# A change to a kernel

A Trainium2 kernel in raw Bass. Each change is traced through the code before it is run; then its result is given, and at the end why.

## The inputs

From the reference program:

~~~python
D_MODEL = 1024
BATCH = 1
SEQ = 512
DEPTH = 2
DEC_BATCH = 8
DEC_SEQ = 8
PAST_LEN = 256
PAGE_SIZE = 128
EPS = 1e-6
DN_HEADS = 4
DN_HEAD_DIM = 128
DN_WIDTH = DN_HEADS * DN_HEAD_DIM
CONV_WIDTH = 4
DN_CHUNK = 64
SWA_GROUPS = ((128, 1), (512, 4), (2048, 16))
N_SWA_GROUPS = len(SWA_GROUPS)
SWA_HEADS = 4
SWA_HEAD_DIM = 64
SWA_WIDTH = N_SWA_GROUPS * SWA_HEADS * SWA_HEAD_DIM
SWA_OUT = SWA_HEADS * SWA_HEAD_DIM
SWA_BLOCK = 128
ROPE_THETA = 10000.0
POOL_WINDOWS = (2, 4, 8, 16)
N_POOL_GROUPS = len(POOL_WINDOWS)
POOL_GROUP = 384
POOL_WIDTH = N_POOL_GROUPS * POOL_GROUP
POOL_BUF = max(POOL_WINDOWS) - 1
N_BRANCH = 3
IN_SIZES = (3 * DN_WIDTH, DN_WIDTH, DN_HEADS, DN_HEADS, 3 * SWA_WIDTH, POOL_WIDTH, N_BRANCH * D_MODEL)
IN_COLS = sum(IN_SIZES)
PEER_KEYS = 128
PEER_EXPERTS = PEER_KEYS * PEER_KEYS
PEER_HEADS = 8
PEER_TOPK = 16
PEER_DKEY = 256
PEER_BLOCK = 128
kernel_name = "hybrid_deltanet_dilated_pool_peer_step"
~~~

The reference program's inputs, by name, type and shape:

~~~text
x_prompt: float32 [1, 512, 1024]
x_sample: float32 [8, 8, 1024]
state_delta: float32 [2, 8, 4, 128, 128]
state_conv: float32 [2, 8, 3, 1536]
cache_win0: float32 [2, 8, 128, 2, 4, 64]
cache_win1: float32 [2, 8, 256, 2, 4, 64]
cache_win2: float32 [2, 8, 256, 2, 4, 64]
state_pool: float32 [2, 8, 15, 1536]
norm_mix: float32 [2, 1024]
w_in: float32 [2, 1024, 8968]
conv_w: float32 [2, 4, 1536]
a_log: float32 [2, 4]
dt_bias: float32 [2, 4]
dn_norm: float32 [2, 128]
w_pool: float32 [2, 4, 384, 384]
pool_scale: float32 [2, 1536]
w_branch: float32 [2, 2304, 1024]
w_out: float32 [2, 1024, 1024]
norm_ffn: float32 [2, 1024]
peer_query: float32 [2, 1024, 2048]
peer_subkeys: float32 [2, 2, 128, 128]
peer_up: float32 [2, 16384, 1024]
peer_down: float32 [2, 16384, 1024]
norm_final: float32 [1024]
~~~

## The kernel

This version passes the check below. Parts that the changes do not touch are left out, as marked.

~~~python
import itertools
import math
import numpy as np
from contextlib import ExitStack
import concourse.bass as bass
from concourse import mybir
F32 = mybir.dt.float32
U32 = mybir.dt.uint32
ALU = mybir.AluOpType
ACT = mybir.ActivationFunctionType
AX = mybir.AxisListType
D = 1024
DEPTH = 2
SEQ, NB, NT = 512, 8, 8
# ... lines 15 to 20 left out
SLOTS, SD = 4, 64
# ... lines 22 to 30 left out
KEYS, PH, TOPK = 128, 8, 16
EXPERTS = KEYS * KEYS
NQ = PH * 2
P = 128
TILES = 5
KT = D // P
NS = NB * NT
# ... lines 38 to 47 left out
_at = 0
# ... lines 49 to 102 left out
class Semaphores:
    def __init__(self, make, keep, mixing, experts):
# ... lines 105 to 107 left out
        self.map0 = make("map0")
        self.slab0 = make("slab0")
        self.slab1 = make("slab1")
        self.slab_free = make("slab_free")
        self.stored = mixing("stored")
        self.link_act = make("link_act")
        self.link_dve = make("link_dve")
# ... lines 115 to 119 left out
        self.act_a = make("act_a")
# ... lines 121 to 134 left out
        self.mean_in = make("mean_in")
        self.rooted = make("rooted")
        self.normed = make("normed")
        self.turned = make("turned")
# ... lines 139 to 144 stand in the diff
        self.dots_done = experts("dots_done")
        self.added = experts("added")
        self.next_gamma = experts("next_gamma")
        self.next_squared = experts("next_squared")
# ... lines 149 to 154 left out
        self.x_half = experts("x_half")
# ... lines 156 to 161 left out
        self.x_copied = experts("x_copied")
# ... lines 163 to 166 left out
        self.scored = experts("scored")
        self.far_scored = self.act_c
# ... lines 169 to 179 left out
        self.scored0 = experts("scored0")
# ... lines 181 to 214 left out
AT_MIX, AT_LATE, AT_WORK = 0, 8192, 16384
AT_OC = AT_WORK + 16384
class Room:
    def __init__(self, nc, at, end):
        self.nc, self.at, self.end = nc, at, end
    def __call__(self, name, shape, dt=F32):
        at = self.at
# ... lines 222 to 251 left out
    for first, last in g.runs[1 - g.turn]:
        pool.sem_clear(range(first, last + 1))
def clear_single(pool, runs):
    for first, last in runs:
        pool.sem_clear(range(first, last + 1))
IDENT_AT = CONST["ident"][0]
def opening(nc, g, t, places):
    s = g.s
    sb = places.inner.above()
# ... lines 261 to 265 left out
    with nc.Block() as block:
# ... lines 267 to 280 left out
        def _(act):
            act.dma_start(gam[:], t["norm_mix"][bass.ds(0, 1)].broadcast_to([P, D])).then_inc(s.loaded2, 16)
            act.dma_start(g.consts[:, known], t["consts"][:, known]).then_inc(s.loaded, 16)
            def turned(n):
                act.wait_ge(s.turned, n + 1)
                nc.scalar.copy(g.hT[:, 0:4, cols(n)], g.ps[:, 2 * (n % 2), :].rearrange("p (k c) -> p k c", k=4)[:, :, 0:ROWS[n]]
                               ).then_inc(s.act_a, 1)
# ... lines 288 to 321 left out
        def _(pe):
            pe.wait_ge(s.loaded, 16)
            for n in range(TILES):
                r = ROWS[n]
                pe.wait_ge(s.normed, n + 1)
                if n >= 2:
                    pe.wait_ge(s.act_a, n - 1)
# ... lines 329 to 342 left out
        last = nc.tensor.matmul(part_b(g, u), weights(k), rhs(k)[:, HALF:TOK], start=k == 0, stop=k == nk - 1)
# ... lines 344 to 352 left out
def load_slabs(sp, g, ring, sources, ahead=0):
    slab = (g.s.slab0, g.s.slab1)
    for i, src in enumerate(sources):
        if i < ahead:
            continue
        if i >= 2:
            sp.wait_ge(g.s.slab_free, i - 1)
        nk, w = src.shape[1], src.shape[2]
        sp.dma_start(ring[:, i % 2, 0:nk * w].rearrange("p (k c) -> p k c", k=nk), src).then_inc(slab[i % 2], 16)
def slab_ready(eng, g, i, ahead=0):
    if i >= ahead:
        eng.wait_ge((g.s.slab0, g.s.slab1)[i % 2], 16 * ((i - ahead) // 2 + 1))
# ... lines 365 to 372 left out
        sb = g.space(AT_LATE)
# ... lines 374 to 377 left out
        self.ring = self.inner("ring", [P, 2, 4096])
# ... lines 379 to 387 left out
def delta_in(nc, g, t, o, l, zT, cc, vecs, ab, heads, ring, slabs, sb):
# ... lines 389 to 394 left out
    with nc.Block() as block:
# ... lines 396 to 403 left out
        def _(pe):
            for u in range(16):
# ... lines 406 to 412 left out
                if u % 4 == 3:
                    pe.wait_ge(s.pe_a, u + 1)
                    pe.sem_inc(s.slab_free, 1)
                if u in (8, 9):
# ... lines 417 to 421 left out
                    for k in range(KT):
                        at = 32 * (k % 4)
# ... lines 424 to 430 left out
                        last = nc.tensor.matmul(g.ps[0:ROWS[n], 6, n * 8:n * 8 + 8], parts[:, cols(n)], table(g, "fold"), start=True, stop=True)
# ... lines 432 to 446 left out
        def _(act):
# ... lines 448 to 453 left out
            for u in range(16):
                act.wait_ge(s.pe_a, u + 1)
                if u < 12:
                    nc.scalar.copy(ext[:, u, CONV - 1:CONV - 1 + HALF], part_a(g, u)).then_inc(s.act_a, 1)
                else:
                    nc.scalar.activation(zT[:, u - 12, 0:HALF], part_a(g, u), ACT.Silu).then_inc(s.act_a, 1)
# ... lines 460 to 480 left out
        def _(dve):
            link = Link(dve, s.link_dve)
            def convolve(c):
                dve.wait_ge(s.act_a, c + 1)
# ... lines 485 to 491 left out
                nc.vector.tensor_scalar(out_p, ins_p(0), wt(0), None, ALU.mult).then_inc(s.link_dve, 1)
                link.n += 1
                link(nc.vector.tensor_scalar(out_s, ins_s(0), wt(0), None, ALU.mult))
                for w in range(1, CONV):
                    nc.vector.scalar_tensor_tensor(out=out_p, in0=ins_p(w), scalar=wt(w), in1=out_p, op0=ALU.mult,
                                                   op1=ALU.add).then_inc(s.link_dve, 1)
# ... lines 498 to 504 left out
            for u in range(16):
# ... lines 506 to 518 left out
                if 0 <= c < NORMED:
                    dve.wait_ge(s.pe_e, c + 1)
                    link(nc.vector.tensor_scalar(rn[:, c, 0:SEQ], g.ps[:, 7, :], EPS, None, ALU.add))
                    nc.vector.tensor_scalar(rn[:, c, SEQ:TOK], g.ps[:, 5, 0:NS], EPS, None, ALU.add).then_inc(s.dve_d, 1)
# ... lines 523 to 540 left out
def delta_chunks(nc, g, t, o, l, zT, cc, vecs, ab, heads, gb, sb, slab):
# ... lines 542 to 554 left out
    bank = lambda b, r, w: g.ps[0:r, b, 0:H * w].rearrange("p (h c) -> p h c", h=H)
# ... lines 556 to 574 left out
    with nc.Block() as block:
        @block.tensor
        def _(pe):
# ... lines 578 to 607 left out
            def update(n, j):
                r = ROWS[n]
                if j == 0:
                    pe.wait_ge(s.masked, made((n, j)))
                else:
                    pe.wait_ge(s.act_a, mixed((n, j)))
                    pe.wait_ge(s.started, n + 1)
                    if j > 1:
                        pe.wait_ge(s.dve_a, mixed((n, j - 1)))
                if j < LEVELS - 1:
                    if before((n, j), firsts):
                        pe.wait_ge(s.inv_done, before((n, j), firsts))
                    for h in range(H):
                        if j == 0:
                            last = nc.tensor.matmul(g.ps[0:r, inv_bank((n, j)), h * r:(h + 1) * r], heads_of(lowm, n)[:, h], ident(g, r),
                                                    start=True, stop=True)
                        else:
                            last = nc.tensor.matmul(g.ps[0:r, inv_bank((n, j)), h * r:(h + 1) * r], heads_of(invT, n)[:, h],
                                                    heads_of(mid, n)[:, h], start=True, stop=True)
                    last.then_inc(s.inv_sum, 1)
                if j > 0:
                    if before((n, j), mids):
                        pe.wait_ge(s.dve_a, before((n, j), mids))
                    for h in range(H):
                        last = nc.tensor.matmul(g.ps[0:r, invT_bank((n, j)), h * r:(h + 1) * r], heads_of(mid, n)[:, h],
                                                heads_of(invT, n)[:, h], start=True, stop=True)
                    last.then_inc(s.pe_b, 1)
# ... lines 635 to 685 left out
        def _(dve):
# ... lines 687 to 728 left out
            def update(n, j):
                r = ROWS[n]
                if j < LEVELS - 1:
                    dve.wait_ge(s.inv_sum, first_part((n, j)))
                    if j > 0:
                        dve.wait_ge(s.inv_done, first_part((n, j - 1)))
                    nc.vector.tensor_tensor(heads_of(inv, n), bc(ident(g, r), 1, H) if j == 0 else heads_of(inv, n),
                                            bank(inv_bank((n, j)), r, r), ALU.subtract).then_inc(s.inv_done, 1)
                if j > 0:
                    dve.wait_ge(s.pe_b, mixed((n, j)))
                    nc.vector.tensor_tensor(heads_of(invT, n), heads_of(invT, n), bank(invT_bank((n, j)), r, r), ALU.subtract
                                            ).then_inc(s.dve_a, 1)
# ... lines 741 to 797 left out
    with nc.Block() as block:
# ... lines 799 to 994 left out
        def _(dve):
# ... lines 996 to 1002 left out
            def next_state(n):
# ... lines 1004 to 1006 left out
                to = state[:, (n + 1) % 2]
# ... lines 1008 to 1031 left out
            def sample_state(u):
                h, half = u // 2, u % 2
                part = st[:, h, 4 * half:4 * half + 4]
# ... lines 1035 to 1081 left out
        self.layer, self.halves, self.before, self.units = layer_of, halves, before, units
# ... lines 1083 to 1092 left out
class Gates:
# ... lines 1094 to 1103 left out
        self.ring, self.out, self.weights_in, self.stored = ring, out, weights_in, stored
# ... lines 1105 to 1115 left out
    def project(self, pe, v, bank=7, behind=0, hT=None):
# ... lines 1117 to 1134 left out
    def copy(self, act, v, bank=7):
# ... lines 1136 to 1140 left out
        at = c.start - self.columns.start
# ... lines 1142 to 1147 left out
def window_stage(nc, g, t, o, l, slots, slab):
    late, sb = g.space(AT_LATE), g.space(AT_WORK)
# ... lines 1150 to 1164 left out
WB = 384
VALUE_STORES = 16 * 12
def store_rows(eng, o, l, kv, rows, done):
    heads2 = lambda ap: ap.rearrange("b t v h d -> b t v (h d)")
    count = 0
    for i in range(3):
        for n in range(3 if i == 0 else 0, 4):
            at = n * P if i else 0
# ... lines 1173 to 1178 left out
def window_in(nc, g, t, o, l, slab, vals, vals_s, qkT, qkT_s, gates, sb):
    s = g.s
    ring = (slab, sb("ring", [P, KT, WB]))
    qk = sb("qk", [P, TILES, 2 * SW])
    tmp = sb("tmp", [P, 2, 4 * 24 * 32])
    half = lambda n, i: qk[0:ROWS[n], n, :].rearrange("p (h a d) -> p h a d", h=24, a=2)[:, :, i]
# ... lines 1185 to 1295 left out
def window_prompt(nc, g, o, l, vals, vals_s, qkT, gates, caches, sb):
# ... lines 1297 to 1302 left out
    def segments(n):
        out, at = [], 0
# ... lines 1305 to 1312 left out
    place = lambda a, i: (4, a * 256) if i == 0 else (2 * a + i - 1, 0)
# ... lines 1314 to 1325 left out
    with nc.Block() as block:
# ... lines 1327 to 1339 left out
        def _(pe):
            def scores(v):
# ... lines 1342 to 1345 left out
                for a, k in ((0, 0), (1, 1), (0, 1), (1, 2), (0, 2), (1, 0)):
                    i, m0, m = seg[k][0:3]
                    bank, at = place(a, i)
# ... lines 1349 to 1377 left out
            def values(v):
# ... lines 1379 to 1382 left out
                for j, (i, m) in enumerate(tiles):
                    for a in range(2):
                        at = i * 256 + (h0 + a) * SD
# ... lines 1386 to 1456 left out
S_CACHED, S_OWN = 5 * P, QUAD * NT
# ... lines 1458 to 1477 left out
def window_samples(nc, g, t, l, vals_s, qkT_s, gates, caches, turned, low, high, slots):
# ... lines 1479 to 1489 left out
    with nc.Block() as block:
# ... lines 1491 to 1502 left out
        def _(pe):
# ... lines 1504 to 1506 left out
            def scores(u):
# ... lines 1508 to 1517 left out
                for j, (i, m) in enumerate(CACHE_TILES):
                    for c in range(QUAD):
                        to = g.ps[32 * c:32 * c + 32, bank + j // 4, (j % 4) * P:(j % 4 + 1) * P]
                        nc.tensor.matmul(to, apart[:, 2 * i + pair, half * QUAD + c].rearrange("p a t -> p (a t)"),
                                         caches.keys[half][:, c, 2 * j + pair, :], start=True, stop=True)
                for i in range(3):
                    for c in range(QUAD):
                        to = g.ps[32 * c:32 * c + 32, bank + 1, P + i * S_OWN:P + (i + 1) * S_OWN]
# ... lines 1526 to 1628 left out
        def _(dve):
# ... lines 1630 to 1641 left out
            def normalise(u):
                dve.wait_ge(s.act_b, u + 1)
                link(nc.vector.reciprocal(stat[:, u % 2, 3:4], stat[:, u % 2, 2:3]))
                nc.vector.tensor_scalar(sc[u % 2][:], sc[u % 2][:], stat[:, u % 2, 3:4], None, ALU.mult).then_inc(s.dve_d, 1)
            def turned(u):
# ... lines 1647 to 1651 left out
                nc.vector.tensor_copy(pT[:, u % 2, 4], g.ps[:, bank, 0:P]).then_inc(s.link_dve, 1)
                link.n += 1
                nc.vector.tensor_copy(pT[own, u % 2, 5:8], g.ps[own, bank, P:4 * P].rearrange("p (k c) -> p k c", k=3)).then_inc(s.dve_c, 1)
                dve.wait_ge(s.link_dve, link.n)
            def out(u):
                half, pair = S_UNITS[u]
                at = SEQ + half * S_OWN
                dve.wait_ge(s.pe_c, u + 1)
                for a in range(2):
# ... lines 1661 to 1663 left out
                    if a == 0:
                        ins.then_inc(s.link_dve, 1)
                        link.n += 1
                dve.wait_ge(s.link_dve, link.n)
# ... lines 1668 to 1696 left out
SLOT = 4096
# ... lines 1698 to 1702 left out
def pool_stage(nc, g, t, o, l, oc, slots, merge, gates):
    s = g.s
    sb, high = g.space(AT_WORK), g.space(AT_OC + PW // P * TOK)
# ... lines 1706 to 1719 left out
    with nc.Block() as block:
        @block.sync
        def _(sp):
            sp.dma_start(old[:], layer(t["pool"], l)).then_inc(s.loaded, 16)
            sp.dma_start(pool_slab(slots, 1), pool_weights(t, l, 1)).then_inc(s.slab0, 16)
            for k in range(2):
                sp.dma_start(wp[:, k], layer(t["w_pool"], l)[group(k)]).then_inc(maps_in[k], 16)
            sp.wait_ge(s.slab_free, 1)
            sp.dma_start(pool_slab(slots, 2), pool_weights(t, l, 2)).then_inc(s.slab1, 16)
            sp.wait_ge(s.pe_d, 6)
            sp.dma_start(wp[:, 0], layer(t["w_pool"], l)[group(2)]).then_inc(maps_in[0], 16)
            sp.wait_ge(s.slab_free, 2)
# ... lines 1732 to 1735 left out
            sp.wait_ge(s.slab_free, 3)
# ... lines 1737 to 1758 left out
        def _(pe):
# ... lines 1760 to 1771 left out
            def raw(p):
# ... lines 1773 to 1776 left out
                elif p % 4 == 0:
                    pe.wait_ge((s.slab1, s.slab0)[p // 4 % 2], 16)
                if p >= 2:
                    if l == 0:
                        pe.wait_ge(s.act_a, p - 1)
# ... lines 1782 to 1788 left out
                if p % 4 == 3:
                    pe.wait_ge(s.pe_a, p + 1)
                    pe.sem_inc(s.slab_free, 1)
# ... lines 1792 to 1799 left out
        def _(act):
            def raw(p):
# ... lines 1802 to 1811 left out
                nc.scalar.copy(ext[:, k % 2, c, PBUF:PBUF + HALF], bank_a(p)).then_inc(s.act_a, 1)
# ... lines 1813 to 1828 left out
        def _(dve):
# ... lines 1830 to 1845 left out
            def means(p):
# ... lines 1847 to 1850 left out
                else:
                    dve.wait_ge(s.act_a, p + 1)
# ... lines 1853 to 1863 left out
                nc.vector.scalar_tensor_tensor(out=d[:, SEQ:TOK].rearrange("p (b j) -> p b j", b=NB),
                                               in0=src[:, UP:UW].rearrange("p (b j) -> p b j", b=NB)[:, :, PBUF:], scalar=1.0 / w,
                                               in1=smp(k % 2, c)[:, :, PBUF:], op0=ALU.mult, op1=ALU.subtract).then_inc(s.link_dve, 1)
# ... lines 1867 to 1883 left out
        self.g, self.l, self.slots = g, l, slots
# ... lines 1885 to 1898 left out
class Output:
    ORDER = (4, 0, 1, 2, 3)
    def __init__(self, nc, g, t, l, oc, merge, rows, late):
        self.nc, self.g, self.l, self.merge, self.rows, self.late = nc, g, l, merge, rows, late
        self.src = (g.oa, g.ob, oc)
        self.w_o, self.gamma = rows_of(layer(t["w_out"], l)), t["norm_ffn"][bass.ds(l, 1)]
        sb = g.space(AT_WORK)
# ... lines 1906 to 1910 left out
    def place(self, n):
        return self.ORDER.index(n)
# ... lines 1913 to 1916 left out
    def sync(self, sp):
# ... lines 1918 to 1925 left out
        sp.dma_start(self.gam[:], self.gamma.broadcast_to([P, D])).then_inc(s.loaded2, 16)
    def turn(self, pe, n):
# ... lines 1928 to 1932 left out
        if n == 2:
            pe.wait_ge(s.scored0, 2)
# ... lines 1935 to 1997 left out
    def vector(self, dve, link, first_route):
        nc, g, s = self.nc, self.g, self.g.s
        for u, (j, b) in enumerate(self.columns):
            dve.wait_ge(s.gate_open, j + 1)
            dve.wait_ge(s.branch_sum, u + 1)
            to, gt = (self.merged[:, j, :] if b == 0 else self.term[:]), self.merge.gate(j)[:, b]
            nc.vector.tensor_tensor(to[:, 0:HALF], gt[:, 0:HALF], g.ps[:, u % 2, 0:HALF], ALU.mult).then_inc(s.link_dve, 1)
            link.n += 1
            nc.vector.tensor_tensor(to[:, HALF:TOK], gt[:, HALF:TOK], g.ps[:, 2 + u % 2, 0:HALF], ALU.mult).then_inc(s.branch_read, 1)
# ... lines 2007 to 2011 left out
        for v, n in enumerate(self.ORDER):
# ... lines 2013 to 2017 left out
            for i in range(2):
                part = g.x[0:r, n, i * 512:(i + 1) * 512]
                dve.wait_ge(s.out_sum, 2 * v + (2 if n == 4 else i + 1))
                at = i * NS if n == 4 else 0
                nc.vector.tensor_tensor(part, part, g.ps[at:at + r, self.bank(n, i), :], ALU.add).then_inc(s.x_added, 1)
# ... lines 2023 to 2031 left out
class Late:
    def __init__(self, room):
        self.places = room[:, 0:LATE * 2 * D].rearrange("p (i d) -> p i d", i=LATE)
        parts, at = [], 0
# ... lines 2036 to 2041 left out
        self.hT, self.ring, self.keysT = parts
class Router:
    def __init__(self, nc, g, sb, sc, sc0, ids, gates):
        self.nc, self.g, self.sc, self.sc0, self.ids, self.gates = nc, g, sc, sc0, ids, gates
        self.top, self.at = sb("top", [P, 2, TOPK]), sb("at", [P, 2, TOPK], U32)
# ... lines 2047 to 2059 left out
    def part(self, dve, link, n, h, k):
        r, v, g = ROWS[n], self.nc.vector, self.g
        if k < 2:
            if n == 0:
                dve.wait_ge(g.s.scored0, 2 * h + k + 1)
            elif n == 1:
                dve.wait_ge(g.s.scored, 2 * h + k + 1)
            else:
                dve.wait_ge(g.s.far_scored, 2 * (2 * h + k + 1))
            data = self.sc0[0:r, h % 2, k] if n == 0 else self.sc[0:r, 2 * h + k, n - 1]
            self.top16(link, self.top[0:r, k], self.at[0:r, k], data)
        elif k == 2:
            link(v.tensor_tensor(self.cand[0:r].rearrange("p (a b) -> p a b", a=TOPK), bc(self.top[0:r, 0], 2, TOPK),
                                 bc(self.top[0:r, 1], 1, TOPK), ALU.add))
            self.top16(link, self.best[0:r], self.pos[0:r], self.cand[0:r])
            v.tensor_tensor(self.gates[self.chosen(n, h)], self.best[0:r], self.best[0:r, 0:1].broadcast_to([r, TOPK]), ALU.subtract
                            ).then_inc(g.s.gate_in, 1)
        else:
            link(v.tensor_single_scalar(self.two[0:r, 0], self.pos[0:r], 4, op=ALU.logical_shift_right))
            link(v.tensor_single_scalar(self.two[0:r, 1], self.pos[0:r], 15, op=ALU.bitwise_and))
            link(v.tensor_copy(self.twof[0:r], self.two[0:r]))
            link(v.tensor_copy(self.atf[0:r], self.at[0:r]))
            iota = table(g, "iota", r).unsqueeze(1).unsqueeze(1).broadcast_to([r, 2, TOPK, TOPK])
            link(v.tensor_tensor(self.pick[0:r], iota, bc(self.twof[0:r], 3, TOPK), ALU.is_equal))
            link(v.tensor_tensor(self.pick[0:r], self.pick[0:r], bc(self.atf[0:r], 2, TOPK), ALU.mult))
            link(v.reduce_sum(self.num[0:r], self.pick[0:r], AX.X))
            link(v.scalar_tensor_tensor(out=self.num[0:r, 0], in0=self.num[0:r, 0], scalar=float(KEYS), in1=self.num[0:r, 1],
                                        op0=ALU.mult, op1=ALU.add))
            v.tensor_scalar(self.ids[self.chosen(n, h)], self.num[0:r, 0], g.before[0:r], None, ALU.add).then_inc(g.s.routed, 1)
    def gate_exp(self, act, n, h):
        s, r, i = self.g.s, ROWS[n], ROUTES.index((n, h))
# ... lines 2091 to 2095 left out
    def normalise(self, dve, link, n, h):
        v, s, r, i = self.nc.vector, self.g.s, ROWS[n], ROUTES.index((n, h))
        gt = self.gates[self.chosen(n, h)]
        dve.wait_ge(s.gate_exp, i + 1)
        link(v.reciprocal(self.den[0:r, i % 2, 1:2], self.den[0:r, i % 2, 0:1]))
        v.tensor_scalar(gt, gt, self.den[0:r, i % 2, 1:2], None, ALU.mult).then_inc(s.gate_ready, 1)
GROUP = 2
DIAGS = 8
CHOICES = PH * TOPK
COUNT = [CHOICES * ROWS[n] // P for n in range(TILES)]
PAIRS = sum(COUNT)
STEP = TOPK // GROUP
# ... lines 2108 to 2118 stand in the diff
EARLY, MIXED, LATE = 8, 2, 2
# ... lines 2120 to 2137 stand in the diff
GO_ON = (10, 11, 1, 2, 3, 4, 0, 5, 6, 7)
def place_of(q):
    if q < BEGUN:
        return BEGIN[q % len(BEGIN)]
    if q < EXTENDED:
        return FEW[(q - BEGUN) % len(FEW)]
    return GO_ON[(q - EXTENDED) % len(GO_ON)]
# ... lines 2145 to 2148 left out
LAST_TILE = TILES - 1
ROUTES_DONE = max(max(ROUTE_AT), TILE_END[2] + 2)
BATCHES = ((0, 1, 2), ROUTES_DONE + 1), ((3,), TILE_END[TILES - 2] + 5)
GATES_AT = BATCHES[0][1] + 15
def batch_of(n):
    return next(i for i, (tiles, _) in enumerate(BATCHES) if n in tiles)
# ... lines 2155 to 2159 left out
    return [tiles for tiles, start in BATCHES if i == start + len(tiles) + 2]
def rows_at(i):
    return [n for tiles, start in BATCHES for n in tiles if i == start + len(tiles) + 4 + 2 * (n - tiles[0])]
def turns_at(i):
# ... lines 2164 to 2170 stand in the diff
        self.gamma = t["norm_mix"][bass.ds(l + 1, 1)] if hT is not None else t["norm_final"]
        sb = g.space(AT_MIX + KT * TOK)
        self.gam, self.junk, self.ss, self.spare = sb("gam", [P, D]), sb("junk", [P, D]), sb("ss", [P, 8]), sb("spare", [P, 8])
        if hT is not None:
            late = g.space(AT_LATE + LATE * 2 * D)
            self.ahead = Gates(nc, g, t, RUN_AHEAD, late("gate_ring", [P, GATE_RING, KT, P]), late("gate_out", [P, GATE_OUT, AHEAD]), 0,
                               g.s.ahead_weights, g.s.ahead_stored)
    def sync(self, sp):
        s, g = self.g.s, self.g
        if self.hT is not None:
            sp.wait_ge(s.pe_b, NQ)
            sp.wait_ge(s.far_sums, NQ)
            for i in range(GATE_RING):
                self.ahead.load(sp, i)
        sp.dma_start(self.gam[:], self.gamma.broadcast_to([P, D])).then_inc(s.next_gamma, 16)
        if self.hT is None:
            for n in range(LAST_TILE):
                sp.wait_ge(s.next_rows, n + 1)
                sp.dma_start(self.o["y_p"][0, n * P:(n + 1) * P], self.rows[:, n]).then_inc(s.y_stored, 16)
            for a in range(2):
                sp.wait_ge(s.next_rows, LAST_TILE + a + 1)
                sp.dma_start(self.o["y_s"].rearrange("b t d -> (b t) d")[:, a * 512:(a + 1) * 512],
                             self.rows[0:NS, LAST_TILE, a * 512:(a + 1) * 512]).then_inc(s.y_stored, 16)
            sp.wait_ge(s.y_stored, 16 * (LAST_TILE + 2))
        else:
# ... lines 2196 to 2198 left out
            for i in range(2):
                sp.wait_ge(s.downs_done, len(BY_GROUP) - 2 + i)
                to, src = self.places.first_slab(i)
                sp.dma_start(to, src).then_inc(s.in_slab[i], 16)
    def scalar(self, act, i):
        nc, g, s = self.nc, self.g, self.g.s
        for n in squares_at(i):
            if n == 0:
# ... lines 2207 to 2213 stand in the diff
            batch = self.ss[:, tiles[0]:tiles[-1] + 1]
            nc.scalar.activation(batch, batch, ACT.Sqrt).then_inc(s.next_rooted, 1)
        if self.hT is not None:
            for n in turns_at(i):
# ... lines 2218 to 2252 left out
    def tensor(self, pe, i):
# ... lines 2254 to 2263 left out
        for v in gates_at(i):
            if v == 0:
                pe.wait_ge(s.scored0, NQ)
                pe.wait_ge(s.scored, NQ)
                pe.wait_ge(s.far_scored, 2 * NQ)
# ... lines 2269 to 2271 left out
    def last_scalar(self, act):
        nc, g, s = self.nc, self.g, self.g.s
        act.wait_ge(s.next_squared, LAST_TILE)
# ... lines 2275 to 2277 left out
        for a in range(2):
            act.wait_ge(s.x_half, a + 1)
            if a:
                act.wait_ge(s.square_half, 2)
            nc.scalar.activation(self.junk[0:NS, 0:512], g.x[0:NS, LAST_TILE, a * 512:(a + 1) * 512], ACT.Square,
                                 accum_out=self.spare[0:NS, a:a + 1]).then_inc(s.square_half, 1)
        act.wait_ge(s.next_mean, len(BATCHES) + 1)
        root = self.ss[0:NS, LAST_TILE:TILES]
        nc.scalar.activation(root, root, ACT.Sqrt).then_inc(s.next_rooted, 1)
        if self.hT is not None:
            act.wait_ge(s.next_turned, LAST_TILE + 1)
            self.copy_half(nc.scalar.copy, LAST_TILE, 0)
    def last_vector(self, dve, link):
# ... lines 2291 to 2299 stand in the diff
        link(nc.vector.tensor_scalar(root, root, 1.0 / D, EPS, ALU.mult, ALU.add))
        nc.vector.reciprocal(root, root).then_inc(s.next_mean, 1)
        dve.wait_ge(s.next_rooted, len(BATCHES) + 1)
        dve.wait_ge(s.x_half, 2)
        for a in range(2):
            self.scale(LAST_TILE, slice(a * 512, (a + 1) * 512))
        if self.hT is not None:
            dve.wait_ge(s.next_turned, LAST_TILE + 2)
            self.copy_half(nc.vector.tensor_copy, LAST_TILE, 1)
    def last_tensor(self, pe):
        s = self.g.s
        if self.hT is not None:
            pe.wait_ge(s.next_hT_a, LAST_TILE)
            pe.wait_ge(s.next_hT_b, LAST_TILE)
            for a in range(2):
                pe.wait_ge(s.next_rows, LAST_TILE + a + 1)
                self.turn(pe, LAST_TILE, a).then_inc(s.next_turned, 1)
def score_expert_stage(nc, g, t, l, rows, sc, sc0, ids, gates, router, late, w_q, out, sb, following):
    s = g.s
    table_rows = t["peer"].rearrange("l e d -> (l e) d")
# ... lines 2320 to 2333 stand in the diff
    columns = lambda u, a: slice(NEAR, TOK) if a else slice(P if u < 2 else 0, NEAR)
    asked = lambda u, a: halves.index((u, a)) + 1
    tile_group = lambda n: min(i for i, (m, c) in enumerate(BY_GROUP) if m == n)
    with nc.Block() as block:
        @block.sync
        def _(sp):
            out.sync(sp)
            sp.wait_ge(s.branch_sum, out.units)
            sp.wait_ge(s.branch_read, out.units)
            sp.dma_start(late.keysT[:], layer(t["subkeys_t"], l)).then_inc(s.loaded, 16)
# ... lines 2344 to 2350 stand in the diff
            sp.wait_ge(s.routed, len(HEADS))
            sp.dma_start(ids[NS:P, 4, 0:CHOICES // 2], ids[0:NS, 4, CHOICES // 2:]).then_inc(s.doubled, 16)
            sp.dma_start(gates[NS:P, 4, 0:CHOICES // 2], gates[0:NS, 4, CHOICES // 2:]).then_inc(s.doubled, 16)
            following.sync(sp)
        @block.gpsimd
        def _(pool):
            clear_other_set(pool, g)
            for i, (n, c0) in enumerate(BY_GROUP):
                if n == TILES - 1 and c0 == 0:
                    pool.wait_ge(s.doubled, 48)
                elif n < TILES - 1 and c0 % TOPK == 0:
                    pool.wait_ge(s.routed, ROUTES.index((n, c0 // TOPK)) + 1)
                for k in range(GROUP):
                    q, c = i * GROUP + k, c0 + k
                    if q == FREE_FIRST:
                        pool.wait_ge(s.out_sum, 2 * TILES)
                    if q == EXTENDED:
                        pool.wait_ge(s.pe_b, NQ)
                        pool.wait_ge(s.far_sums, NQ)
                    if LAST[q] >= 0:
                        pool.wait_ge(s.downs_done, LAST[q] // GROUP + 1)
                    pool.indirect_dma_start(place(q), None, table_rows,
                                            bass.IndirectOffsetOnAxis(ap=ids[:, n, c:c + 1], axis=0)).then_inc(s.pair[PLACE[q]], 16)
# ... lines 2374 to 2396 stand in the diff
                    dve.wait_ge(s.doubled, 48)
                for k in range(GROUP):
                    q = i * GROUP + k
                    up = place(q)[:, 0:D]
# ... lines 2401 to 2412 stand in the diff
                    dve.wait_ge(s.diagonal, (i - 1) * GROUP)
                nc.vector.tensor_tensor(weight[:, i % 2], gel[:, i % 2], gates[:, n, c0:c0 + GROUP], ALU.mult).then_inc(s.weighted, 1)
                following.vector(dve, link, i)
            following.last_vector(dve, link)
            link(nc.vector.tensor_scalar(g.before[:], g.before[:], float(EXPERTS), None, ALU.add))
        @block.scalar
        def _(act):
            def query(u, a):
                i, c = halves.index((u, a)), columns(u, a)
# ... lines 2422 to 2424 left out
                nc.scalar.copy(qT[:, u % 2, c], g.ps[:, 4 + i % 2, 0:c.stop - c.start]).then_inc(s.act_a, 1)
# ... lines 2426 to 2429 left out
            def first_scores():
                for u in range(2):
                    act.wait_ge(s.pe_d, u + 1)
                    nc.scalar.copy(sc0[:, 0, u, :], g.ps[:, 2 + u, 0:P]).then_inc(s.scored0, 1)
            def scores(u, a):
                if a:
                    act.wait_ge(s.far_sums, u + 1)
                    nc.scalar.copy(sc[:, u, 1:3, :], g.ps[:, 7, 0:2 * P].rearrange("p (n k) -> p n k", n=2)).then_inc(s.far_scored, 1)
                    nc.scalar.copy(sc[0:NS, u, 3, :], g.ps[0:NS, 7, 2 * P:3 * P]).then_inc(s.far_scored, 1)
                    return
                act.wait_ge(s.pe_b, u + 1)
                if u >= 2:
                    if u >= 4:
                        act.wait_ge(s.routed, ROUTES.index((0, u // 2 - 2)) + 1)
                    nc.scalar.copy(sc0[:, u // 2 % 2, u % 2, :], g.ps[:, 6, 0:P]).then_inc(s.scored0, 1)
                nc.scalar.copy(sc[:, u, 0, :], g.ps[:, 6, P:2 * P]).then_inc(s.scored, 1)
            def ask(kind, u, a):
                if kind == "query":
                    query(u, a)
                else:
                    scores(u, a)
            out.scalar(act, first_queries, first_scores)
            for kind, u, a in FIRST_ASKED[:2]:
                ask(kind, u, a)
            out.turned(act, nc.scalar.copy, 3, 0)
            for kind, u, a in FIRST_ASKED[2:4]:
                ask(kind, u, a)
            router.gate_exp(act, 0, 0)
            for kind, u, a in FIRST_ASKED[4:]:
                ask(kind, u, a)
            for i, (n, c0) in enumerate(BY_GROUP):
# ... lines 2461 to 2464 left out
                if i in slots and slots[i][2] == 3:
                    router.gate_exp(act, *slots[i][0:2])
                act.wait_ge(s.weighted, i + 1)
                for k in range(GROUP):
                    q = i * GROUP + k
                    if q >= DIAGS:
# ... lines 2471 to 2478 stand in the diff
        def _(pe):
            def query(u, a):
                i, c = halves.index((u, a)), columns(u, a)
                if a == 0:
                    pe.wait_ge(unit_ring[u % Q_RING], 16 * (u // Q_RING + 1))
# ... lines 2484 to 2490 stand in the diff
                pe.wait_ge(s.hT_a, out.place(0) + 1)
                pe.wait_ge(s.hT_b, out.place(0) + 1)
                for u in range(2):
                    pe.wait_ge(unit_ring[u], 16)
                    for k in range(KT):
                        last = nc.tensor.matmul(g.ps[:, 2 + u, 0:P], late.ring[:, u, k, :], late.hT[:, k, cols(0)], start=k == 0, stop=k == KT - 1)
                    last.then_inc(s.pe_e, 1)
            def first_scores():
                pe.wait_ge(s.loaded, 16)
                for u in range(2):
                    pe.wait_ge(s.act_e, u + 1)
                    nc.tensor.matmul(g.ps[:, 2 + u, 0:P], qT[:, u, cols(0)], late.keysT[:, u, :], start=True, stop=True).then_inc(s.pe_d, 1)
            def scores(u, a):
                pe.wait_ge(s.act_a, asked(u, a))
                if a == 0:
                    if u:
                        pe.wait_ge(s.scored, u)
                    pe.wait_ge(s.scored0, max(u, 2))
                elif u:
                    pe.wait_ge(s.far_scored, 2 * u)
                for n in range(2, TILES) if a else range(1 if u < 2 else 0, 2):
                    at = (n - 2 * a) * P
                    last = nc.tensor.matmul(g.ps[0:ROWS[n], 6 + a, at:at + P], qT[:, u % 2, cols(n)],
                                            late.keysT[:, u % 2, :], start=True, stop=True)
                last.then_inc(s.far_sums if a else s.pe_b, 1)
            def ask(kind, u, a):
                if kind == "query":
                    query(u, a)
# ... lines 2519 to 2534 stand in the diff
            pe.wait_ge(s.hT_a, out.place(1) + 1)
            pe.wait_ge(s.hT_b, out.place(1) + 1)
            for kind, u, a in FIRST_ASKED[:2]:
                ask(kind, u, a)
            out.turn(pe, 3)
            pe.wait_ge(s.x_added, out.added(3))
            for kind, u, a in FIRST_ASKED[2:4]:
                ask(kind, u, a)
            pe.wait_ge(s.hT_a, TILES)
            pe.wait_ge(s.hT_b, TILES)
# ... lines 2545 to 2552 stand in the diff
                pe.wait_ge(s.diagonal, (i + 1) * GROUP)
                for m in range(2):
                    last = sums(i, n, m) if n < LAST_TILE else sample_sums(i, n, m)
# ... lines 2556 to 2558 left out
def build(nc, t, o):
    with ExitStack() as ctx:
        g = State()
        sb = lambda name, shape, dt=F32: ctx.enter_context(nc.sbuf_tensor(fresh(name), shape, dt))
        numbers = []
        def common():
            made, numbers = {}, []
            def once(name):
                if name not in made:
                    made[name] = ctx.enter_context(nc.semaphore(name))
                    numbers.append(made[name].num)
# ... lines 2570 to 2580 left out
        def one_set(suffix):
            numbers = []
            def make(name):
                sem = ctx.enter_context(nc.semaphore(name + suffix))
                numbers.append(sem.num)
# ... lines 2586 to 2594 left out
        g.before = sb("before", [P, 1])
# ... lines 2596 to 2598 left out
        g.ps = ctx.enter_context(nc.psum_tensor("ps", [P, 8, 512], F32))
# ... lines 2600 to 2603 left out
        for l in range(DEPTH):
# ... lines 2605 to 2608 left out
            slots = [g.space(AT_LATE + i * SLOT)("slot", [P, SLOT]) for i in range(2)]
# ... lines 2610 to 2616 left out
            router = Router(nc, g, ffn, sc, sc0, ids, gates)
            late = Late(g.space(AT_LATE)("late", [P, LATE_WORDS]))
            w_q = lambda u: layer(t["peer_query"], l)[u]
# ... lines 2620 to 2689 left out
~~~

## The check

Each version is built for the chip and then run in the instruction-level simulator with its race detector on. The run must end, and the outputs must be finite and agree with the reference within bounds. A version can fail by a data race, a semaphore race, a deadlock, NaN or inf, wrong values, a read of memory that it has not written, or a refusal by the build. The simulator fills memory that was never written with NaN and refuses most reads of bytes that still belong to an earlier tile.

## Change 1, to the kernel above

~~~diff
--- before.py
+++ after.py
@@ -139,6 +139,7 @@
         self.out_done = make("out_done")
         self.ahead_weights = [self.dve_a, self.dve_b, self.dve_c]
         self.rows_in = [self.loaded2, self.copied]
+        self.units_in = [self.slab0, self.slab1, self.map0, self.slab_free]
         self.keys_in = [self.loaded, self.loaded2, self.map0]
         self.values_in = self.copied
         self.ahead_stored = [self.dve_d, self.dve_e]
@@ -2108,11 +2109,13 @@
 HEADS = [(n, h) for n in range(TILES) for h in range(PH)]
 BY_GROUP = [(n, c) for n in range(TILES) for c in range(0, COUNT[n], GROUP)]
 ROUTE_AT = {}
+SECOND_EARLY = 4
 for _h in range(PH):
-    for _at, _head in ({0: (0, _h + 1), 4: (1, _h)} if _h < PH - 1 else {0: (1, _h)}).items():
-        ROUTE_AT.update({_h * STEP + _at + k: _head + (k,) for k in range(4)})
-for _i, _head in enumerate(itertools.product(range(2, TILES), range(PH), range(4))):
-    ROUTE_AT[PH * STEP + _i] = _head
+    for _at, _head in ((0, (0, _h + 1)), (4, (1, _h // 2))):
+        if _head[1] < PH and (_at == 0 or _h % 2):
+            ROUTE_AT.update({_h * STEP + _at + k: _head + (k,) for k in range(4)})
+for _i, _head in enumerate(HEADS[PH + SECOND_EARLY:]):
+    ROUTE_AT.update({PH * STEP + 22 * _i // 5 + k: _head + (k,) for k in range(4)})
 ROUTES = [(0, 0)] + [ROUTE_AT[i][0:2] for i in sorted(ROUTE_AT) if ROUTE_AT[i][2] == 0]
 assert sorted(ROUTES) == sorted(HEADS)
 TILE_END = [max(i for i, (m, c) in enumerate(BY_GROUP) if m == n) for n in range(TILES)]
@@ -2120,18 +2123,16 @@
 LATE_WORDS = 4 * 2 * D
 PLACES = EARLY + MIXED + LATE
 AT_MIXED = AT_MIX + 4096
-EXTENDED = 114
-Q_RING = 3
+EXTENDED = 154
+Q_RING = 4
 NEAR = 2 * P
-FIRST_ASKED = (("query", 0, 0), ("query", 1, 0), ("scores", 0, 0), ("scores", 1, 0), ("query", 0, 1), ("query", 2, 0), ("scores", 0, 1),
-               ("query", 1, 1), ("query", 3, 0), ("scores", 1, 1), ("scores", 2, 0), ("scores", 3, 0))
-REST_ASKED = {0: (("query", 2, 1),), 1: (("scores", 2, 1), ("query", 3, 1)), 2: (("scores", 3, 1),)}
-ASKED = {0: ("query", 0, 0), 1: ("query", 1, 0), 2: ("scores", 0, 0), 3: ("scores", 1, 0),
-         4: ("query", 0, 1), 5: ("query", 1, 1), 6: ("scores", 0, 1), 7: ("scores", 1, 1)}
+FIRST_ASKED = (("query", 0, 0), ("query", 1, 0), ("scores", 0, 0), ("scores", 1, 0),
+               ("query", 2, 0), ("query", 3, 0), ("scores", 2, 0), ("scores", 3, 0))
+ASKED = {0: (("query", 0, 1),), 1: (("query", 1, 1),), 2: (("scores", 0, 1), ("query", 4, 0)), 3: (("query", 5, 0),),
+         4: (("scores", 1, 1),), 5: (("scores", 4, 0),), 6: (("scores", 5, 0),)}
 def asked_at(i):
     step, at = divmod(i, STEP)
-    kind, v, a = ASKED[at]
-    return REST_ASKED.get(i, ()) + (((kind, 2 * (step + 2) + v, a),) if step + 2 < PH else ())
+    return [(kind, 2 * step + v, a) for kind, v, a in ASKED.get(at, ()) if step < PH and 2 * step + v < NQ]
 FREE_FIRST = 3
 BEGIN, BEGUN = (8, 9, 7, 0, 1, 2, 3, 4, 5, 6), 32
 FEW = (7, 0, 1, 2, 3, 4, 5, 6)
@@ -2164,7 +2165,9 @@
     return rows_at(i - 2)
 def gates_at(i):
     return [v for v in range(GATE_RUNS[RUN_AHEAD].total) if GATES_AT + 4 * v // 3 == i]
-ORDER_OF_TILES = ((0, 0), (1, 1), (0, 1), (1, 0))
+QUARTERS = ((0, 0), (1, 1), (0, 1), (1, 0))
+SUM_BANK = (0, 4, 0, 0, 0)
+FOLD_AT = {TILE_END[n] + (2 if n < 2 else 1): n for n in range(TILES - 1)}
 class NextNorm:
     def __init__(self, nc, g, t, l, o, rows, hT, places):
         self.nc, self.g, self.t, self.l, self.o, self.rows, self.hT, self.places = nc, g, t, l, o, rows, hT, places
@@ -2207,7 +2210,7 @@
                 act.wait_ge(s.routed, len(HEADS))
             else:
                 act.wait_ge(s.next_squared, n)
-            act.wait_ge(s.x_copied, 2 * (n + 1))
+            act.wait_ge(s.x_copied, n + 1)
             nc.scalar.activation(self.junk[:], g.x[:, n, :], ACT.Square, accum_out=self.ss[:, n:n + 1]).then_inc(s.next_squared, 1)
         for tiles in roots_at(i):
             act.wait_ge(s.next_mean, batch_of(tiles[0]) + 1)
@@ -2291,9 +2294,9 @@
         nc, g, s = self.nc, self.g, self.g.s
         dve.wait_ge(s.downs_done, len(BY_GROUP))
         for a in range(2):
-            to = g.x[0:NS, LAST_TILE, a * 512:(a + 1) * 512]
-            link(nc.vector.tensor_tensor(to, to, g.ps[0:NS, a, :], ALU.add))
-            nc.vector.tensor_tensor(to, to, g.ps[NS:P, a, :], ALU.add).then_inc(s.x_half, 1)
+            to, bank = g.x[0:NS, LAST_TILE, a * 512:(a + 1) * 512], SUM_BANK[LAST_TILE] + a
+            link(nc.vector.tensor_tensor(to, to, g.ps[0:NS, bank, :], ALU.add))
+            nc.vector.tensor_tensor(to, to, g.ps[NS:P, bank, :], ALU.add).then_inc(s.x_half, 1)
         dve.wait_ge(s.square_half, 3)
         root = self.ss[0:NS, LAST_TILE:TILES]
         link(nc.vector.tensor_tensor(root, self.spare[0:NS, 0:1], self.spare[0:NS, 1:2], ALU.add))
@@ -2320,14 +2323,15 @@
     landed = lambda q: 16 * (l * USES[PLACE[q]] + TURN[q] + 1)
     early, qT = g.space(AT_WORK)("early", [P, EARLY, 2 * D]), sb("qT", [P, 2, TOK])
     dot, gel, weight = (sb(name, [P, 2, GROUP]) for name in ("dot", "gel", "weight"))
-    diag = sb("diag", [P, DIAGS, NS])
+    diag, fourth = sb("diag", [P, DIAGS, NS]), sb("fourth", [P, KT, P])
     mixed = g.space(AT_MIXED)("mixed", [P, MIXED, 2 * D])
     def place(q):
         i = PLACE[q]
         if i < EARLY:
             return early[:, i]
         return mixed[:, i - EARLY] if i < EARLY + MIXED else late.places[:, i - EARLY - MIXED]
-    unit_ring = (s.slab0, s.slab1, s.map0)
+    unit_ring = s.units_in
+    weights_of = lambda u: late.ring[:, u % Q_RING] if u % Q_RING < Q_RING - 1 else fourth[:]
     slots = ROUTE_AT
     asking = [asked_at(i) for i in range(len(BY_GROUP))]
     halves = [(u, a) for part in [FIRST_ASKED] + asking for kind, u, a in part if kind == "query"]
@@ -2344,7 +2348,7 @@
             for u in range(NQ):
                 if u >= Q_RING:
                     sp.wait_ge(s.pe_a, asked(u - Q_RING, 1))
-                sp.dma_start(late.ring[:, u % Q_RING], w_q(u)).then_inc(unit_ring[u % Q_RING], 16)
+                sp.dma_start(weights_of(u), w_q(u)).then_inc(unit_ring[u % Q_RING], 16)
             sp.wait_ge(s.normed, 1)
             sp.dma_start(rows[NS:P, 4, :], rows[0:NS, 4, :]).then_inc(s.doubled, 16)
             sp.wait_ge(s.gate_ready, len(HEADS))
@@ -2374,23 +2378,22 @@
         @block.vector
         def _(dve):
             link = Link(dve, s.link_dve)
-            opened = []
-            def route(n, h, k):
-                if k == 0 and (n, h) != (0, 0):
-                    router.normalise(dve, link, *opened[-1])
-                router.part(dve, link, n, h, k)
-                if k == 3:
-                    opened.append((n, h))
             def first_route():
                 for k in range(4):
-                    route(0, 0, k)
+                    router.part(dve, link, 0, 0, k)
             def fold(n):
                 dve.wait_ge(s.downs_done, TILE_END[n] + 1)
-                for r in range(2):
-                    rows_of_half = slice(r * NS, (r + 1) * NS)
-                    to = g.x[rows_of_half, n, :].rearrange("p (a c) -> p a c", a=2)
-                    link(nc.vector.tensor_tensor(to, to, g.ps[0:NS, 2 * r:2 * r + 2, :], ALU.add))
-                    nc.vector.tensor_tensor(to, to, g.ps[NS:P, 2 * r:2 * r + 2, :], ALU.add).then_inc(s.x_copied, 1)
+                for c in range(2):
+                    for r in range(2):
+                        half, b = slice(r * NS, (r + 1) * NS), SUM_BANK[n] + 2 * r
+                        to = g.x[half, n, :].rearrange("p (a c) -> p a c", a=2)
+                        last = nc.vector.tensor_tensor(to, to, g.ps[c * NS:(c + 1) * NS, b:b + 2, :], ALU.add)
+                        if c == 0:
+                            last.then_inc(s.link_dve, 1)
+                            link.n += 1
+                    if c == 0:
+                        dve.wait_ge(s.link_dve, link.n)
+                last.then_inc(s.x_copied, 1)
             out.vector(dve, link, first_route)
             for i, (n, c0) in enumerate(BY_GROUP):
                 if (n, c0) == (TILES - 1, 0):
@@ -2401,12 +2404,14 @@
                     dve.wait_ge(s.pair[PLACE[q]], landed(q))
                     nc.vector.scalar_tensor_tensor(out=up, in0=up, scalar=1.0, in1=rows[:, n, :], op0=ALU.mult,
                                                    op1=ALU.mult, accum_out=dot[:, i % 2, k:k + 1]).then_inc(s.dots_done, 1)
-                if c0 == 0 and n:
-                    fold(n - 1)
+                if i in FOLD_AT:
+                    fold(FOLD_AT[i])
+                if i == 0:
+                    router.normalise(dve, link, 0, 0)
+                elif i - 1 in slots and slots[i - 1][2] == 3:
+                    router.normalise(dve, link, *slots[i - 1][0:2])
                 if i in slots:
-                    route(*slots[i])
-                    if slots[i] == ROUTES[-1] + (3,):
-                        router.normalise(dve, link, *ROUTES[-1])
+                    router.part(dve, link, *slots[i])
                 dve.wait_ge(s.gelus, i + 1)
                 dve.wait_ge(s.gate_ready, ROUTES.index((n, c0 // TOPK)) + 1 if n < TILES - 1 else len(HEADS))
                 if i >= 2:
@@ -2471,8 +2476,9 @@
                         act.wait_ge(s.downs_done, (q - DIAGS) // GROUP + 1)
                     nc.scalar.activation(diag[:, q % DIAGS, :], table(g, "ident2"), ACT.Copy, scale=weight[:, i % 2, k:k + 1]
                                          ).then_inc(s.diagonal, 1)
-                for kind, u, a in asking[i]:
-                    ask(kind, u, a)
+                if i:
+                    for kind, u, a in asking[i - 1]:
+                        ask(kind, u, a)
                 following.scalar(act, i)
             following.last_scalar(act)
         @block.tensor
@@ -2484,7 +2490,7 @@
                 if i >= 2:
                     pe.wait_ge(s.act_a, i - 1)
                 for k in range(KT):
-                    last = nc.tensor.matmul(g.ps[:, 4 + i % 2, 0:c.stop - c.start], late.ring[:, u % Q_RING, k, :],
+                    last = nc.tensor.matmul(g.ps[:, 4 + i % 2, 0:c.stop - c.start], weights_of(u)[:, k, :],
                                             late.hT[:, k, c], start=k == 0, stop=k == KT - 1)
                 last.then_inc(s.pe_a, 1)
             def first_queries():
@@ -2519,16 +2525,18 @@
                 else:
                     scores(u, a)
             def sums(i, n, m):
-                for r, k in ORDER_OF_TILES:
+                for r, k in QUARTERS:
                     q, half = i * GROUP + k, slice(r * NS, (r + 1) * NS)
-                    last = nc.tensor.matmul(g.ps[k * NS:(k + 1) * NS, 2 * r + m, :], diag[half, q % DIAGS, :],
-                                            place(q)[half, D + m * 512:D + (m + 1) * 512], start=i == tile_group(n), stop=i == TILE_END[n])
+                    last = nc.tensor.matmul(g.ps[k * NS:(k + 1) * NS, SUM_BANK[n] + 2 * r + m, :], diag[half, q % DIAGS, :],
+                                            place(q)[half, D + m * 512:D + (m + 1) * 512], start=i == tile_group(n),
+                                            stop=i == TILE_END[n])
                 return last
             def sample_sums(i, n, m):
                 for k in range(GROUP):
                     q = i * GROUP + k
-                    last = nc.tensor.matmul(g.ps[k * NS:(k + 1) * NS, m, :], diag[:, q % DIAGS, :],
-                                            place(q)[:, D + m * 512:D + (m + 1) * 512], start=i == tile_group(n), stop=i == TILE_END[n])
+                    last = nc.tensor.matmul(g.ps[k * NS:(k + 1) * NS, SUM_BANK[n] + m, :], diag[:, q % DIAGS, :],
+                                            place(q)[:, D + m * 512:D + (m + 1) * 512], start=i == tile_group(n),
+                                            stop=i == TILE_END[n])
                 return last
             out.tensor(pe, first_queries, first_scores)
             pe.wait_ge(s.x_added, out.added(2))
@@ -2545,8 +2553,15 @@
             for kind, u, a in FIRST_ASKED[4:]:
                 ask(kind, u, a)
             for i, (n, c0) in enumerate(BY_GROUP):
-                if c0 == 0 and n:
-                    pe.wait_ge(s.x_copied, 2 * n)
+                if c0 == 0 and n == 1:
+                    pe.wait_ge(s.act_a, len(halves))
+                    pe.wait_ge(s.scored0, NQ)
+                    pe.wait_ge(s.scored, NQ)
+                    pe.wait_ge(s.far_scored, 2 * NQ)
+                elif c0 == 0 and n == 2:
+                    pe.wait_ge(s.x_copied, 1)
+                elif c0 == 0 and n:
+                    pe.wait_ge(s.x_copied, n)
                 for kind, u, a in asking[i]:
                     ask(kind, u, a)
                 following.tensor(pe, i)
~~~

### Trace

1. The hunks in order.
   - `units_in` gains `slab_free` as a fourth semaphore.
   - `ROUTE_AT` is rebuilt with `SECOND_EARLY`.
   - `EXTENDED` goes 114→154, `Q_RING` 3→4, and `FIRST_ASKED`/`ASKED` are rebuilt.
   - `QUARTERS`, `SUM_BANK`, `FOLD_AT` are new.
   - Scalar's wait on `x_copied` becomes n+1.
   - `last_vector` takes its banks from `SUM_BANK`.
   - `fourth` is allocated and `weights_of` selects it.
   - The sync loop loads `weights_of(u)`.
   - `fold` and the place of `normalise` change.
   - Scalar asks `asking[i - 1]`.
   - PE queries read `weights_of`; sums use `SUM_BANK`.
   - PE waits at the tile starts change.

2. `slab_free` as a DMA semaphore. The sets are cleared alternately (`clear_other_set`), and `pool_stage` waits for small counts from zero, so each stage appears to start at zero. Units 3, 7, 11, 15 add 16 each; PE waits 16, 32, 48, 64. Could two loads of one slot be in flight? Load u+4 waits `pe_a` for query (u,1), which follows PE's own wait for load u. Closed on the printed lines. Whether `Output` or `Gates` raises `slab_free` in this block lies in left-out lines.

3. Routes. COUNT is 128 ×4 and 64, so there are 288 groups and TILE_END is 63, 127, 191, 255, 287. Slots 8h..8h+3 hold (0,h+1) for h=0..6; slots 12, 28, 44, 60 hold (1,0..3). `HEADS[12:]` has 28 heads starting at 64 + 22i//5: 64, 68, 72, 77, ..., 182. Gaps are 4 or 5, so four-slot runs never overlap. Total 1+7+4+28 = 40; the assert holds. Last slot is 185, so ROUTES_DONE stays 193. Head (1,4) is complete at 67, needed at 96; (2,0) starts at 81, needed at 128.

4. Does every head get normalised, in `ROUTES` order? (0,0) at i=0; the others at the group after k=3, the last at 186. Scalar's `gate_exp` runs in iteration i of the k=3 slot, needing `gate_in` from k=2 one group earlier, then Vector waits for it at i+1. `gate_ready` reaches 40. At i=0 `normalise` precedes the wait for `gate_ready` ≥ 1. No circle here.

5. Query order. `halves`: (0,0),(1,0),(2,0),(3,0), then at i=0 (0,1)=4, i=1 (1,1)=5, i=2 (4,0)=6, i=3 (5,0)=7, then i=8 (2,1)=8. Steps to 7 give (15,1) at 57; near queries stop at (15,0) in step 5. The count is 32. PE's query 4 at i=0 needs `act_a` ≥ 3, given by the first four asks. PE scores(0,1) at i=2 needs `act_a` ≥ 5; Scalar copies query 4 in its iteration 1, after `weighted` 2, which needs no sum of group 2. Query 6 needs load 4, released by `pe_a` ≥ 5 from i=0. PE scores(5,0) at i=6 needs `scored` ≥ 5, copied in Scalar iteration 6; that iteration's diagonals need `downs_done` ≥ 3, and PE has finished six groups. Vector at i=8 needs `scored0` 5, given by Scalar iteration 6. The last far score is asked at 60 and copied at 61. No deadlock.

6. Is `qT` overwritten early? It has two slots by u. The copy of query (4,0) waits for that query; left-out lines may add waits, but by the Trainium skill's TensorE page matmuls complete in program order, and scores(2,0) is queued ahead of query (4,0). Far (2,1) at i=8 follows scores(0,1) at i=2 in the same way. `sc0` reuse keeps its `routed` wait: u=6 needs (0,1), routed in slot 3.

7. Banks. Tile 0 sums use 0..3, tile 1 uses 4..7, the others 0..3. Asked queries use 4 and 5, asked near scores 6, far scores 7. At group 64 PE waits `act_a` 32, `scored0` 16, `scored` 16, `far_scored` 32: all reads of 4..7 are over. Fold 0 at 65 reads 0..3 while PE writes 4..7; tile 2 at 128 waits `x_copied` ≥ 1. Fold 1 at 129 reads 4..7 against writes in 0..3. Group 192 waits 3, given by Vector's fold at 192, which needs only `downs_done` 192. Group 256 waits 4, again from its own group's fold. Gates use banks 6 and 7 from 209, after the wait for 3. No collision among these.

8. `start` per bank and half: in each group each (r,k,m) appears once and hits bank SUM_BANK+2r+m on partitions 64k. Only the first group of a tile starts. Sample sums end in banks 0 and 1, which `last_vector` reads. Sums are consistent.

9. `fold`. At c=0, r=0,1 each raise `link_dve`; the wait covers both before c=1 rereads `to`. At c=1 only the r=1 add raises `x_copied`; the r=0 add raises nothing. Could Scalar read x rows 0..63, or PE overwrite banks, too soon? The Trainium skill's PSUM page says VectorE's queue is strict FIFO, and the Vector page says the next op starts once the pipe empties; the r=1 add then streams 1024 elements before its increment. The sampled `turned` also signals `dve_c` from a second copy after one signalled only by the link. The order holds on that reading, though it rests on in-order completion. Scalar's n+1 agrees with one increment per fold.

10. Places. 154−32 = 122, 122 mod 8 = 2, the same phase as 114. q=152 takes 7 and 153 takes 0; then 10, 11, 1, 2, 3, 4, 0. Place 0 returns at q=160 with `downs_done` 77, while group 80 is next: no stall. Places 10 and 11 lie over `late`; the pool's waits for `pe_b` 16 and `far_sums` 16 follow every query read on PE. `landed` derives from the same tables.

11. `fourth` holds KT·P = 1024 words, 4 KiB per partition, filled by the sync DMA after `branch_sum` and `branch_read`, before query 3 waits for `slab_free` 16. `weights_of(u)[:, k, :]` is [P,128], as before. `late.ring` is indexed 0..2 only, so three places suffice; its allocation and the total of `sb` are left out.

12. Weighing. No certain fault appeared. The riskiest new access is the unsignalled add at c=1, r=0 in `fold`, closed by Vector's FIFO under `last.then_inc(s.x_copied, 1)`. Next are the bank 4..7 sums, closed by the four waits at group 64. Space for `fourth` and other users of `slab_free` remain unseen. The forecast is a pass.

Verdict before the run: it passes the check (chance of passing: 72 in 100).

### Result

The version passed the check. It also gave the right result on a Trainium2 chip.

## Why change 1 passed

A near version deadlocked:

~~~text
DeadlockException: Deadlock detected!
simulate(): machine quiescent with 40 timeline(s) still parked — deadlock:
  Core 0: DVE waits for an instruction of its own.
  Core 0: DVE is stuck at I-9769 (EventSemaphore, just before kernel.py:2424): gate_ready (Sem155) is 10 and must be >= 11. DVE I-9802 (TensorScalarPtr, kernel.py:2102) would add 1, but comes 17 instructions after this wait, on the same engine; 69 m
~~~

From that version to this one:

~~~diff
--- before.py
+++ after.py
@@ -2379,14 +2379,7 @@
         def _(dve):
             link = Link(dve, s.link_dve)
-            opened = []
-            def route(n, h, k):
-                if k == 0 and (n, h) != (0, 0):
-                    router.normalise(dve, link, *opened[-1])
-                router.part(dve, link, n, h, k)
-                if k == 3:
-                    opened.append((n, h))
             def first_route():
                 for k in range(4):
-                    route(0, 0, k)
+                    router.part(dve, link, 0, 0, k)
             def fold(n):
                 dve.wait_ge(s.downs_done, TILE_END[n] + 1)
@@ -2414,8 +2407,10 @@
                 if i in FOLD_AT:
                     fold(FOLD_AT[i])
+                if i == 0:
+                    router.normalise(dve, link, 0, 0)
+                elif i - 1 in slots and slots[i - 1][2] == 3:
+                    router.normalise(dve, link, *slots[i - 1][0:2])
                 if i in slots:
-                    route(*slots[i])
-                    if slots[i] == ROUTES[-1] + (3,):
-                        router.normalise(dve, link, *ROUTES[-1])
+                    router.part(dve, link, *slots[i])
                 dve.wait_ge(s.gelus, i + 1)
                 dve.wait_ge(s.gate_ready, ROUTES.index((n, c0 // TOPK)) + 1 if n < TILES - 1 else len(HEADS))
~~~

The change most easily breaks where a head's gates are normalised, because Vector waits for that step itself: `dve.wait_ge(s.gate_ready, ROUTES.index((n, c0 // TOPK)) + 1 ...)`.

The new `ROUTE_AT` puts head (0,7) in slots 48 to 51, and the next head, (1,3), starts only at 60. In `ROUTES`, (0,7) has index 10, so group 56, the first to use it, needs `gate_ready` 11.

The near version normalised each head but the last only when the next head opened: `if k == 0 and (n, h) != (0, 0): router.normalise(dve, link, *opened[-1])`. Head (0,7) was therefore normalised at group 60, behind group 56's wait on the same engine. The message matches: `gate_ready` is 10, must be 11, and the `TensorScalarPtr` that would add 1 comes later on DVE. Group 56 is the stuck one by the count: only the groups of (0,7), 56 to 63, wait for 11.

This version uses `elif i - 1 in slots and slots[i - 1][2] == 3:`, which normalises (0,7) at 52. The old kernel was protected by its schedule: (1,6) opened at slot 52.

The deciding rule comes from the code and the message: one engine's wait must not precede, in its own stream, the increment it needs.

The trace in hindsight. The forecast was right. Step 4 decided it: it has every head after the first normalised in "the group after k=3". It closes "No circle here" with only i=0 tested, and step 3's deadlines compare route completion or start for (1,4) and (2,0). The tightest gap in the near version, (0,7) at 60 against 56, was not run; here it is 52 against 56.

Step 5's "first four asks" holds only if it means the first four queries, since the first four entries of `FIRST_ASKED` contain two queries; the third query still comes before the loop. Step 9's order argument omits that the Vector page of the Trainium skill lets an op that is not held start earlier. By that page's model the r=1 add is held, since its output starts in quadrant 2 after one in quadrant 0.

Steps 2 and 11 rested on left-out lines, and step 4 on the unseen body of `gate_exp`. The result settles the doubts over space and `slab_free`.

To carry over. When a change respaces a schedule, list for each item the trip that produces its increment and the trip that waits for it on the same engine. A step deferred until "the next item opens" fails where the gap to the next item outgrows the deadline.
